# A change to a kernel

A Trainium2 kernel in raw Bass. Each change is traced through the code before it is run; then its result is given, and at the end why.

## The inputs

From the reference program:

~~~python
D_MODEL = 1024
BATCH = 1
SEQ = 256
DEPTH = 1
DEC_BATCH = 8
DEC_SEQ = 4
PAST_LEN = 256
PAGE_SIZE = 128
HEAD_DIM = 64
N_HEADS_MOBA = D_MODEL // (2 * HEAD_DIM)
N_HEADS_WIN = D_MODEL // (2 * HEAD_DIM)
MOBA_BLOCK = 256
MOBA_TOPK = 3
Q_CHUNK = 128
WIN_PATTERNS = ((128, 1), (512, 4), (2048, 16))
WIN_MAX = 2048
BAND_Q = 128
N_EXPERTS = 32
TOP_K = 4
D_EXPERT = D_MODEL
SWIGLU_LIMIT = 7.0
SWIGLU_ALPHA = 1.702
LN_EPS = 1e-5
RMS_EPS = 1e-6
ATTN_SCALE = HEAD_DIM ** -0.5
DN_ALPHA = (2 * DEPTH) ** 0.25
DN_BETA = (8 * DEPTH) ** -0.25
kernel_name = 'hybrid_moba_longnet_moe_step'
~~~

The reference program's inputs, by name, type and shape:

~~~text
x_prompt: float32 [1, 256, 1024]
x_sample: float32 [8, 4, 1024]
cache_k_moba: float32 [1, 20, 128, 8, 64]
cache_v_moba: float32 [1, 20, 128, 8, 64]
state_k_win: float32 [1, 8, 256, 8, 64]
state_v_win: float32 [1, 8, 256, 8, 64]
page_table: int32 [8, 2]
w_in: float32 [1, 1024, 3072]
gn_moba: float32 [1, 512]
gn_win: float32 [1, 512]
w_out: float32 [1, 1024, 1024]
ln1_g: float32 [1, 1024]
ln1_b: float32 [1, 1024]
w_router: float32 [1, 1024, 32]
b_router: float32 [1, 32]
w_gate_up: float32 [1, 32, 1024, 2048]
b_gate_up: float32 [1, 32, 2048]
w_down: float32 [1, 32, 1024, 1024]
b_down: float32 [1, 32, 1024]
ln2_g: float32 [1, 1024]
ln2_b: float32 [1, 1024]
~~~

## The kernel

This version passes the check below. Parts that the changes do not touch are left out, as marked.

~~~python
from contextlib import ExitStack
import numpy as np
import concourse.bass as bass
from concourse import mybir
F32 = mybir.dt.float32
I32 = mybir.dt.int32
U32 = mybir.dt.uint32
ALU = mybir.AluOpType
ACT = mybir.ActivationFunctionType
AXX = mybir.AxisListType.X
D = 1024
KC = D // 128
SEQ = 256
DB, DS = 8, 4
NS = DB * DS
T = SEQ + NS
TILES = ((0, 128), (128, 128), (256, NS))
H, HD = 8, 64
# ... lines 19 to 27 left out
SCALE = HD ** -0.5
LN_EPS, RMS_EPS = 1e-5, 1e-6
# ... lines 30 to 41 left out
A_DIST, A_MASK, A_SAMP = 0, 384, 384 * 3
SW = PAST + NS
A_END = A_SAMP + 4 * SW
def multiplicity(d):
    return sum((d % dil == 0) & (d <= win) for win, dil in PATTERNS)
def seen(d, group):
    n = (d >= 0) * (multiplicity(d) if group else 1)
    return np.where(n > 0, np.log(np.maximum(n, 1)), NEG).astype(np.float32)
def constant_tables():
    keep = np.zeros((128, C_END), np.float32)
    p = np.arange(128)
    keep[:, C_ID:C_ID + 128] = np.eye(128)
    keep[:, C_TRI:C_TRI + 128] = p[:, None] < p[None, :]
    keep[:, C_ONE:C_ONE + 128] = 1
    keep[:, C_IOTA:C_SEL] = np.arange(CHUNKS * SLOTS)
    for n in range(4):
        for e in range(2):
# ... lines 59 to 66 stand in the diff
        att[:, A_MASK + 384 * g:A_MASK + 384 * (g + 1)] = seen(d, g)
    b, h, q = p // NS, p // DS % H, p % DS
    for g in range(2):
        for quad in range(2):
            t = PAST + q[:, None]
            key = np.concatenate([np.arange(PAST), PAST + np.arange(NS) % DS])[None, :]
            dist = t - key
            s = seen(dist, g) - np.array(SLOPES)[h][:, None] * dist
            other = np.arange(NS)[None, :] // DS != 4 * quad + b[:, None]
            s[:, PAST:][other] = NEG
            at = A_SAMP + (2 * g + quad) * SW
            att[:, at:at + SW] = np.maximum(s, NEG)
    return keep, att
# ... lines 80 to 82 left out
    def on(self, ins, by=1):
# ... lines 84 to 86 left out
def build_layer(nc, x_prompt, x_sample, cache_k, cache_v, state_k, state_v, page_table, w_in, gn_moba,
                gn_win, w_out, ln1_g, ln1_b, w_router, b_router, w_gate_up, b_gate_up, w_down, b_down,
                ln2_g, ln2_b, keep_table, att_table,
# ... lines 90 to 93 left out
    def place(name, shape, at=None, dt=F32):
        size = 4 * int(np.prod(shape[1:]))
        if at is None:
            at = cursor[0]
            cursor[0] += size + (-size) % 32
        assert at + size <= nc.sbuf_usable_end, (name, at + size - nc.sbuf_usable_end)
        return nc.alloc_sbuf_tensor_at(name, shape, dt, offset=at)
# ... lines 101 to 107 left out
    outT = place("outT", [128, KC, T], at=acc_at)
    otS = place("otS", [128, 4, HD], at=acc_at + 9216)
# ... lines 110 to 120 left out
    share_at = cursor[0]
# ... lines 122 to 131 left out
    share_end = cursor[0]
    ring_at = cursor[0]
    ring = [place(f"ring{s}", [128, 4096]) for s in range(RING)]
    top_at = cursor[0]
    xtok = place("xtok", [128, D])
    ln_gs, ln_bs = place("ln_gs", [128, 256]), place("ln_bs", [128, 256])
    wrt = place("wrt", [128, KC, E], at=share_at)
    brt = place("brt", [128, E], at=share_at + 1024)
    mask3 = place("mask3", [128, 3, E], at=share_at + 1152)
    lg = place("lg", [128, 3, E], at=share_at + 1536)
# ... lines 142 to 148 stand in the diff
    headS = place("headS", [128, 2, 384])
    headPT = [place(f"headPT{i}", [128, 2, 384]) for i in range(2)]
    kstage = [None, place("kstage1", [128, G])]
    assert cursor[0] <= share_end
    bdn = place("bdn", [E, D], at=ybuf_at)
    combT = place("combT", [E, T], at=spread_at)
    at = [ring_at + 16384 * n for n in range(RING)]
    vring = [place("vring0", [128, 4, 2, G], at=at[0])] * 3 + [place("vring3", [128, 4, 2, G], at=at[5])]
    kT = [place(f"kT{m}", [128, 4, PAST], at=(at[6] + 24576 if m < 2 else at[1] - 8192) + 4096 * m) for m in range(KTURNED)]
    xT = place("xT", [128, KC, T], at=at[2])
    headPT.append(place("headPT2", [128, 2, 384], at=at[2] + 9216))
    sampPT = place("sampPT", [128, 2, 3, 128], at=at[2] + 12288)
    square = place("square", [128, SEQ], at=at[2] + 15360)
    qkT = place("qkT", [128, 16, T], at=at[3])
    vtok = place("vtok", [128, 3, 2, G], at=at[3] + 18432)
    kstage[0] = place("kstage0", [128, G], at=at[3] + 30720)
    kring = place("kring", [128, KRING, 2, G], at=at[5])
# ... lines 166 to 172 stand in the diff
    sampP = place("sampP", [128, SW])
    bank = [nc.alloc_psum_tensor(f"bank{i}", [128, 512], F32) for i in range(8)]
    names = """ident_in consts_in x_in0 x_in1 x_in2 pages_in w_in_landed0 w_in_landed1 w_in_landed2 wout_in0 wout_in1
# ... lines 176 to 182 stand in the diff
        hx_ready hx_last hx_turned hxT_ready routed logits_used expo_ready masks_ready
        weights_ready counted comb_turned combT_ready spread_down route_ready unit0 unit1 unit2 unit3 unit4
        unit5 unit6 unit7 unit_used first_in att_in blk_in gn_in bias_in bias_used picked gathered xtok_ready
        slots_turned xg_ready
        gate_up_done clipped sigmoided act_ready act_turned actT_ready pickw_turned spread_ready down_done
        y_ready mixed added y_varied y_rooted y_scaled y_centred y_gained hx_gained y_normed y_done y_moments y_shared
        sums_whole copies_out
        results_out dve_done pool_done dve_moe pass_added""".split()
    names += [f"half_in{u}" for u in range(10)]
    sems = {n: nc.alloc_semaphore(n) for n in names}
    S = type("Semaphores", (), sems)
# ... lines 194 to 220 left out
    def s_(c, n=1, rows=slice(0, 128)):
# ... lines 222 to 230 left out
    MSQ = {12: 0, 14: 1, 16: 2, 18: 3, 23: 4, 25: 5, 26: 6, 27: 7}
# ... lines 232 to 245 left out
    def mix_bank(n):
        return 6 if n in (5, 7) else 4
    def earlier_in_bank(n):
        return max([p for p in range(n) if mix_bank(p) == mix_bank(n)], default=None)
# ... lines 250 to 255 left out
    def pair_of(p):
        return slice(2 * p, 2 * p + 2) if isinstance(p, int) else bass.ds(p * 2, 2)
# ... lines 258 to 268 left out
    def further_passes(eng, more, none, first=lambda: None, last=lambda: None, otherwise=lambda: None):
# ... lines 270 to 289 left out
    def _(sp):
        for t, (t0, n) in enumerate(TILES):
            src = xp[t0:t0 + n, :] if t < 2 else xs
            sp.dma_start(hx[0:n, t, :], src).then_inc(x_in[t], 16)
# ... lines 294 to 301 left out
        def load_keys(m, ap_of, dst, sem):
            g, quad, b4 = key_jobs[m]
            b = 4 * quad + b4
# ... lines 305 to 322 left out
        def load_wout(quarter):
            c = slice(2 * quarter, 2 * quarter + 2)
# ... lines 325 to 334 left out
        for slot in range(1, SLOTS_P):
# ... lines 336 to 346 left out
        def load_unit(p, odd, u, to=None, sem=None):
            slot = slot_of(odd, u)
            dst = (ring[slot] if to is None else to)[:, :].rearrange("p (e n) -> p e n", e=2)
            if u < 8:
                src = w_gate_up[0, pair_of(p), 128 * u:128 * u + 128, :].rearrange("e p n -> p e n")
            else:
                v = 256 * (u - 8)
                src = w_down[0, pair_of(p), v:v + 256, :].rearrange("e (p c) n -> p e (c n)", c=2)
            sp.dma_start(dst, src).then_inc(unit_in[slot] if sem is None else sem, 16)
        def load_last_pair():
            p, m = PAIRS - 1, PAIRS // 2 - 1
            for u in range(8):
                unit_free(m, 1, u)
                dst = ring[slot_of(1, u)][:, :].rearrange("p (e k n) -> p e k n", e=2, k=2)
                k, c = 256 * (u % 4), slice(D * (u // 4), D * (u // 4) + D)
# ... lines 362 to 368 left out
            src = w_down[0, pair_of(p), 768:1024, :].rearrange("e (p c) n -> p e c n", c=2)
            for c in range(2):
                sp.dma_start(dst[:, :, c, :], src[:, :, c, :]).then_inc(half_in[8 + c], 16)
            sp.sem_inc(unit_in[slot_of(1, UNITS - 1)], 16)
        def load_bias(p):
            src = b_gate_up[0, pair_of(p), :].rearrange("e (n c) -> e n c", c=512)
            for n in range(4):
                sp.dma_start(bias_rows[32 * n:32 * n + 2, :], src[:, n, :]).then_inc(S.bias_in, 16)
# ... lines 377 to 390 left out
        sp.wait_ge(S.head_mixed, 5)
# ... lines 392 to 394 left out
        sp.wait_ge(S.head_mixed, 8)
        sp.dma_start(bdn[:, :], b_down[0]).then_inc(S.bdn_in, 16)
        sp.wait_ge(S.msq_done, 8)
# ... lines 398 to 411 left out
        for q in range(4):
            r, c = slice(NS * q, NS * q + NS), slice(256 * q, 256 * q + 256)
# ... lines 414 to 458 left out
        def store_half(t, half):
            c = slice(512 * half, 512 * half + 512)
# ... lines 461 to 476 left out
    def _(pool):
        state_rows = iter([(b, *sd) for b in range(DB) for sd in ((state_k, k_win_s), (state_v, v_win_s))])
        def copy_state(n):
            for _ in range(n):
                b, src, dst = next(state_rows)
                pool.dma_start(dst[0, b, 0:PAST].rearrange("s h d -> s (h d)"),
                               src[0, b].rearrange("s h d -> s (h d)")).then_inc(S.copies_out, 16)
        def block_queries(g):
            pool.wait_ge(S.proj_copied, copied_at(slot_of_tile(g, 0, 3)))
            for j in range(4):
                for half in range(2):
                    r = slice(64 * half, 64 * half + 64)
                    nc.gpsimd.tensor_copy(
                        qblk[r, g, :, j, 8 * j + 4 * half:8 * j + 4 * half + 4],
                        qkT[r, 8 * g + j, SEQ:T].rearrange("p (b q) -> p b q", b=DB)).then_inc(S.qblk_ready, 1)
# ... lines 492 to 531 left out
        def add_bias(x, t, gained, done, nth):
            n = TILES[t][1]
            for half in range(2):
                c = slice(512 * half, 512 * half + 512)
                pool.wait_ge(gained, 2 * nth + half + 1)
                nc.gpsimd.tensor_tensor(x[0:n, t, c], x[0:n, t, c], ln_b[0:n, c], ALU.add).then_inc(done, 1)
        pool.wait_ge(S.ln1_in, 32)
        for nth in range(2):
            add_bias(hx, ORDER[nth], S.hx_gained, S.hx_ready, nth)
# ... lines 541 to 543 left out
    def _(pe):
        def turn(out, in_):
            return nc.tensor.transpose(out, in_, ident[0:in_.shape[0], 0:in_.shape[0]])
        pe.wait_ge(S.ident_in, 16)
        for t, (t0, n) in enumerate(TILES):
            pe.wait_ge(x_in[t], 16)
            for k in range(KC):
                ins = turn(bank[k][:, t0:t0 + n], hx[0:n, t, 128 * k:128 * k + 128])
                if t == 2:
                    ins.then_inc(S.x_turned, 1)
        def project(slot):
# ... lines 555 to 566 left out
                                           start=(k == 0), stop=(k == KC - 1))
                else:
                    ins = nc.tensor.matmul(out[:, 0:256], xT[:, k, 128 * c:128 * c + 128], w[:, k, :],
                                           start=(k == 0), stop=(k == KC - 1))
            if kind == 2 and half == 1 and c == 1:
                for k in range(KC):
                    for n, blk in enumerate((b - 1, b)):
                        ins = nc.tensor.matmul(out[NS * n:NS * n + NS, 256:512], xT[:, k, SEQ:T], wblk[:, blk % 3, k, :],
                                               start=(k == 0), stop=(k == KC - 1), tile_position=(0, NS * n))
            ins.then_inc(S.projected, 1)
        def mean_squares(n):
# ... lines 578 to 585 stand in the diff
            if n:
                pe.wait_ge(S.probs_copied, 2 * n)
            for part in range(2):
                for r in range(2):
                    rows = slice(64 * r, 64 * r + 64)
                    q, k = qkT[rows, 8 * g + j, :], qkT[rows, 8 * g + 4 + j, :]
                    if part == 0:
                        nc.tensor.matmul(bank[2 + r][:, 0:256], q[:, 128:256], k[:, 0:256], start=True, stop=True)
                    else:
                        nc.tensor.matmul(bank[2 + r][:, 256:384], q[:, 0:128], k[:, 0:128], start=True,
                                         stop=True).then_inc(S.head_scored, 1)
        def turn_rows(i, slot):
# ... lines 598 to 603 left out
            if i == 3:
                pe.wait_ge(S.samp_taken, 3)
            for j in range(4):
                ins = turn(bank[5][0:rows, 128 * j:128 * j + 128], qkT[:, 8 * g + 4 + j, t0:t0 + rows])
            ins.then_inc(S.kv_turned, 1)
        def turn_keys(m, slot):
            pe.wait_ge(k_landed[m % KRING], 32 * (m // KRING + 1))
            for c in range(2):
# ... lines 612 to 615 left out
                for j in range(4):
                    ins = turn(bank[5 + c][:, 128 * j:128 * j + 128], kring[:, m % KRING, c, 128 * j:128 * j + 128])
                ins.then_inc(S.keys_turned, 1)
        def samp_scores(q):
            g, quad = divmod(q, 2)
            if q == 1:
                pe.wait_ge(S.samp_copied, 2)
            if q == 2:
                pe.wait_ge(S.samp_taken, 2)
# ... lines 625 to 630 left out
            for part in range(2):
                for j in range(4):
                    for b4 in range(4):
                        out = bank[7][32 * b4:32 * b4 + 32, 0:PAST] if part == 0 else bank[7][32 * b4:32 * b4 + 32, PAST:SW]
                        k = kT[(4 * q + b4) % KTURNED][:, j, :] if part == 0 else qkT[:, 8 * g + 4 + j, SEQ:T]
                        ins = nc.tensor.matmul(out, qblk[:, g, 4 * quad + b4, j, :], k, start=(j == 0), stop=(j == 3),
                                               tile_position=(0, 32 * b4))
            ins.then_inc(S.samp_scored, 1)
        def samp_turn(q):
            pe.wait_ge(S.samp_scaled, q + 1)
            turn(bank[7][:, 0:128], sampP[:, 0:128])
            turn(bank[7][:, 128:256], sampP[:, 128:256])
            turn(bank[7][0:NS, 256:384], sampP[:, 256:SW]).then_inc(S.samp_turned, 1)
        def samp_mix(q):
# ... lines 645 to 648 left out
            if q == 1:
                pe.wait_ge(S.samp_taken, 1)
# ... lines 651 to 654 left out
            for c in range(3):
                for b4 in range(4):
                    p = slice(32 * b4, 32 * b4 + 32)
                    lhs = sampPT[:, q % 2, c, p] if c < 2 else sampPT[0:NS, q % 2, 2, p]
                    rhs = vring[q][:, b4, c, :] if c < 2 else vtok[0:NS, 2, g, :]
                    ins = nc.tensor.matmul(out[p, :], lhs, rhs, start=(c == 0), stop=(c == 2),
                                           tile_position=(0, 32 * b4))
            ins.then_inc(S.samp_mixed, 1)
        def head_turn(n):
            for r in range(2):
                pe.wait_ge(S.head_scaled, 2 * n + r + 1)
                for c, at in enumerate((256, 0, 128)):
                    ins = turn(bank[2 + r][:, 128 * c:128 * c + 128], headS[:, r, at:at + 128])
                ins.then_inc(S.probs_turned, 1)
        def head_mix(n):
            g, j = divmod(n, 4)
            pe.wait_ge(S.probs_copied, 2 * n + 2)
            pe.wait_ge(S.vtok_ready, 6 * g + (2 if j < 2 else 4))
            p = earlier_in_bank(n)
            if p is not None:
                pe.wait_ge(S.msq_taken, p + 1)
# ... lines 676 to 682 stand in the diff
                    v = vtok[:, part, g, 64 * (2 * j + r):64 * (2 * j + r) + 64]
                    rows = slice(64 * r, 64 * r + 64)
                    if part == 0:
                        nc.tensor.matmul(out[rows, 0:256], v, P[:, r, 0:256], start=True, stop=False)
                    else:
                        ins = nc.tensor.matmul(out[rows, 128:256], v, P[:, r, 256:384], start=False, stop=True)
# ... lines 689 to 696 stand in the diff
            t0, rows = TILES[t]
            kw = {"tile_position": (0, NS * half)} if t == 2 else {}
            return nc.tensor.matmul(out_bank(t, half), outT[:, k, t0:t0 + rows], wout[:, k, 512 * half:512 * half + 512],
                                    start=(k == 0), stop=(k == KC - 1), **kw)
        def out_first(t, ks):
            for k in ks:
                for half in range(2):
# ... lines 704 to 710 stand in the diff
            if step == 25:
# ... lines 712 to 723 stand in the diff
            if slot < SLOTS_P:
                project(slot)
            else:
                out_part(slot)
# ... lines 728 to 734 stand in the diff
            if slot in KROWS:
                turn_rows(KROWS[slot], slot)
            if slot in KEY:
                turn_keys(KEY[slot], slot)
            if slot in SAMP_SCORE:
                samp_scores(SAMP_SCORE[slot])
            if slot in SAMP_TURN:
                samp_turn(SAMP_TURN[slot])
            if slot in SAMP_MIX:
                samp_mix(SAMP_MIX[slot])
            if slot in TURN:
# ... lines 746 to 753 stand in the diff
            for a in range(2):
                if nth < 2:
                    pe.wait_ge(S.hx_ready, 2 * nth + a + 1)
                else:
                    pe.wait_ge(S.hx_last, a + 1)
                if nth:
                    pe.wait_ge(S.hxT_ready, 2 * nth)
                for k in range(4 * a, 4 * a + 4):
                    ins = turn(bank[4 + 2 * a][:, 128 * (k % 4):128 * (k % 4) + rows], hx[0:rows, t, 128 * k:128 * k + 128])
                ins.then_inc(S.hx_turned, 1)
        def logits_product(nth):
            t = ORDER[nth]
            t0, rows = TILES[t]
            if nth == 0:
                pe.wait_ge(S.router_in, 32)
            for k in range(KC):
                if k % 4 == 0:
                    pe.wait_ge(S.hxT_ready, 2 * nth + k // 4 + 1)
                ins = nc.tensor.matmul(bank[LOGIT_BANK[nth]][0:rows, 0:E], outT[:, k, t0:t0 + rows], wrt[:, k, :],
                                       start=(k == 0), stop=(k == KC - 1))
            ins.then_inc(S.routed, 1)
        def keep_warm(n, tiles_done):
            pe.wait_ge(S.hx_varied, tiles_done)
            for _ in range(n):
# ... lines 778 to 784 stand in the diff
            ins.then_inc(S.attended, 1)
        pe.wait_ge(S.outT_scaled, 2)
        for k in range(4, KC):
            for half in range(2):
                ins = out_product(2, half, k)
        ins.then_inc(S.attended, 1)
        for k in range(4, KC):
            ins = out_product(1, 0, k)
        ins.then_inc(S.attended, 1)
        turn_hx(0)
# ... lines 795 to 815 left out
        def turn_comb():
            pe.wait_ge(S.weights_ready, 3)
            for t, (t0, rows) in enumerate(TILES):
                ins = turn(bank[4][0:E, t0:t0 + rows], comb[0:rows, t, :])
            ins.then_inc(S.comb_turned, 1)
        def add_biases():
# ... lines 822 to 831 left out
            for q in range(4):
                r, c = slice(NS * q, NS * q + NS), slice(256 * q, 256 * q + 256)
                nc.tensor.matmul(bank[4][r, 0:256], ident[0:NS, 0:NS], hx[0:NS, 2, c], start=True, stop=True,
                                 tile_position=(0, NS * q))
                ins = nc.tensor.matmul(bank[4][r, 256:512], combT[:, SEQ:T], bdn[:, c], start=True, stop=True,
                                       tile_position=(0, NS * q))
# ... lines 838 to 847 left out
        def turn_slots(i, a):
            pe.wait_ge(S.xtok_ready, i * 2 + 2)
            for k in range(4 * a, 4 * a + 4):
                ins = turn(bank[7 - a][:, 128 * (k % 4):128 * (k % 4) + 128], xtok[:, 128 * k:128 * k + 128])
# ... lines 852 to 872 left out
        def turn_weights(i, copied_before):
            pe.wait_ge(S.picked, i * 2 + 2)
            pe.wait_ge(S.xtok_ready, copied_before)
            for t, (t0, rows) in enumerate(TILES):
                ins = turn(bank[6][:, t0:t0 + rows], pickw[0:rows, t, :])
            ins.then_inc(S.pickw_turned, 1)
        def turn_act(i, copied_before, halves=(0, 1)):
            for a in halves:
# ... lines 881 to 885 left out
                for j in range(4 * a, 4 * a + 4):
                    f = 256 * (j // 2)
                    ins = turn(bank[7 - a][:, 128 * (j % 4):128 * (j % 4) + 128], up[:, f + j % 2:f + 256:2])
# ... lines 889 to 908 left out
        def mix_samples(out, start):
            for q in range(4):
                ins = nc.tensor.matmul(out[NS * q:NS * q + NS, 0:256], spread[:, SEQ:T],
                                       ybuf[:, 256 * q:256 * q + 256], start=start, stop=True,
                                       tile_position=(0, NS * q))
# ... lines 914 to 928 left out
        def begin_gate_up(i):
# ... lines 930 to 932 left out
            for n in range(4):
                r = slice(32 * n, 32 * n + 2)
                for e in range(2):
                    ins = nc.tensor.matmul(bank[n][64 * e:64 * e + 64, :],
                                           keep[r, C_SEL + SLOTS * e:C_SEL + SLOTS * (e + 1)],
                                           bias_rows[r, :], start=True, stop=False, tile_position=(32 * n, 64 * e))
# ... lines 939 to 1050 left out
                         stop=True).then_inc(S.y_shared, 1)
    @block.scalar
    def _(act):
        act.dma_start(ident, keep_table[:, C_ID:C_ID + 128]).then_inc(S.ident_in, 16)
        act.dma_start(page_sb[:, :], page_table.rearrange("b j -> (b j)").unsqueeze(0)).then_inc(S.pages_in, 16)
        act.dma_start(gn_rows[0:4, :], gn_moba.rearrange("a (k p) -> (a k) p", p=128)).then_inc(S.gn_in, 16)
        act.dma_start(gn_rows[4:8, :], gn_win.rearrange("a (k p) -> (a k) p", p=128)).then_inc(S.gn_in, 16)
        act.dma_start(keep[:, C_TRI:C_END], keep_table[:, C_TRI:C_END]).then_inc(S.consts_in, 16)
        def copy(out, in_, **kw):
            return nc.scalar.activation(out, in_, ACT.Copy, **kw)
        for k in range(1, KC, 2):
# ... lines 1062 to 1068 stand in the diff
            if i >= 2:
                act.wait_ge(k_stored[i % 2], stored_after(i))
            copy(kstage[i % 2][0:rows, :], bank[5][0:rows, :]).then_inc(S.kstage_ready, 1)
        def copy_keys(m):
            act.wait_ge(S.keys_turned, 2 * m + 1)
            if m >= KTURNED:
                act.wait_ge(S.samp_scored, (m - KTURNED) // 4 + 1)
            copy(kT[m % KTURNED][:, :, 0:128], bank[5][:, :].rearrange("p (j c) -> p j c", j=4)).then_inc(S.keys_copied_act, 1)
        def exponentials(n):
            for r in range(2):
                for t, cols in ((0, slice(256, 384)), (1, slice(0, 256))):
                    act.wait_ge(S.head_maxed, 4 * n + 2 * r + t + 1)
                    nc.scalar.activation(headS[:, r, cols], headS[:, r, cols], ACT.Exp, bias=s_(c_max + 4 * n + 2 * r + t),
# ... lines 1082 to 1086 left out
            nc.scalar.activation(sampP[:, :], sampS[:, :], ACT.Exp, bias=s_(c_smax + q),
                                 accum_out=s_(c_ssum + q)).then_inc(S.samp_exped, 1)
        def samp_probs(q):
            act.wait_ge(S.samp_turned, q + 1)
            if q >= 2:
                act.wait_ge(S.samp_mixed, q - 1)
            copy(sampPT[:, q % 2, 0:2, :], bank[7][:, 0:256].rearrange("p (c q) -> p c q", c=2)).then_inc(S.samp_copied, 1)
            copy(sampPT[0:NS, q % 2, 2, :], bank[7][0:NS, 256:384]).then_inc(S.samp_copied, 1)
        def squares(n):
            act.wait_ge(S.head_mixed, n + 1)
# ... lines 1097 to 1105 stand in the diff
        for slot in range(STEPS):
            if slot < SLOTS_P and not is_v(slot):
                b, c = divmod(slot, 2)
                g, kind, half = BLOCKS[b]
                act.wait_ge(S.projected, slot + 1)
                copy(qkT[:, 8 * g + 4 * kind + 2 * half + c, :], bank[slot % 2][:, 0:T]).then_inc(S.proj_copied, 1)
            if slot in KROWS:
                k_rows(KROWS[slot])
            if slot in KEY:
                copy_keys(KEY[slot])
# ... lines 1116 to 1119 left out
            if slot in SAMP_SCORE:
                samp_exponentials(SAMP_SCORE[slot])
            if slot in SAMP_TURN:
                samp_probs(SAMP_TURN[slot])
            if slot in TURN:
                n = TURN[slot]
                act.wait_ge(S.probs_turned, 2 * n + 1)
                if n >= 4:
                    act.wait_ge(S.head_mixed, n - 3)
                copy(headPT[n % 4][:, 0, :], bank[2][:, 0:384]).then_inc(S.probs_copied, 1)
# ... lines 1130 to 1142 stand in the diff
            nc.scalar.activation(mv[:, 1:2], mv[:, 1:2], ACT.Sqrt).then_inc(rooted, 1)
        def normalise(x, t, scaled, centred, nth):
            n = TILES[t][1]
            mv = s_(c_mv + 4 * t, 4, slice(0, n))
            act.wait_ge(scaled, nth + 1)
            for half in range(2):
                c = slice(512 * half, 512 * half + 512)
                nc.scalar.activation(x[0:n, t, c], x[0:n, t, c], ACT.Identity, bias=mv[:, 2:3],
                                     scale=mv[:, 1:2]).then_inc(centred, 1)
        def copy_turned(nth):
            t0, rows = TILES[ORDER[nth]]
            for a in range(2):
                act.wait_ge(S.hx_turned, 2 * nth + a + 1)
                copy(outT[:, 4 * a:4 * a + 4, t0:t0 + rows],
                     bank[4 + 2 * a][:, :].rearrange("p (k c) -> p k c", k=4)[:, :, 0:rows]).then_inc(S.hxT_ready, 1)
# ... lines 1158 to 1164 stand in the diff
        copy_turned(0)
        root(ORDER[2], S.hx_varied, S.hx_rooted, 2)
        copy_turned(1)
        copy_turned(2)
        act.wait_ge(S.logits_used, 3)
        nc.scalar.activation(s_(c_exp, 12), s_(c_diff, 12), ACT.Exp).then_inc(S.expo_ready, 1)
        def take_gathered(i):
            for a in range(2):
                act.wait_ge(S.gathered, i * 2 + (a + 1))
                copy(xtok[:, 512 * a:512 * a + 512], bank[6 + a][:, :]).then_inc(S.xtok_ready, 1)
# ... lines 1175 to 1178 left out
        def sigmoids(i, ns=range(4)):
            for n in ns:
                c = slice(256 * n, 256 * n + 256)
# ... lines 1182 to 1228 left out
        nc.scalar.activation(s_(c_junk), s_(c_junk), ACT.Sqrt)
        further_passes(act, more, none, first=take_lower, otherwise=take_lower)
        def root_y(nth, t, c):
            act.wait_ge(S.y_varied, nth + 1)
            nc.scalar.activation(s_(c_mv + 4 * t + c), s_(c_mv + 4 * t + c), ACT.Sqrt).then_inc(S.y_rooted, 1)
# ... lines 1234 to 1242 left out
    def _(dve):
        step = Count(S.dve_done)
        def link(ins):
            dve.wait_ge(step.sem, step.on(ins))
        V = nc.vector
# ... lines 1248 to 1263 left out
        def head_front(n):
            g, j = divmod(n, 4)
            for r in range(2):
                link(V.scalar_tensor_tensor(headB[:, r, :], att[:, A_DIST:A_DIST + 384], -SLOPES[2 * j + r],
                                            att[:, A_MASK + 384 * g:A_MASK + 384 * g + 384], ALU.mult, ALU.add))
# ... lines 1269 to 1271 left out
                link(V.scalar_tensor_tensor(headS[:, r, :], bank[2 + r][:, 0:384], SCALE, headB[:, r, :],
                                            ALU.mult, ALU.add))
                dve.sem_inc(S.head_summed, 1)
                for t, cols in ((0, slice(256, 384)), (1, slice(0, 256))):
                    V.tensor_reduce(s_(c_max + 4 * n + 2 * r + t), headS[:, r, cols], AXX, ALU.max,
                                    negate=True).then_inc(S.head_maxed, 1)
        def head_scale(n):
            for r in range(2):
                c = 4 * n + 2 * r
                dve.wait_ge(S.head_exped, c + 2)
                link(V.reciprocal(s_(c_rec + c, 2), s_(c_sum + c, 2)))
# ... lines 1283 to 1292 left out
        def samp_scale(q):
            dve.wait_ge(S.samp_exped, q + 1)
            link(V.reciprocal(s_(c_srec + q), s_(c_ssum + q)))
            V.tensor_scalar(sampP[:, :], sampP[:, :], s_(c_srec + q), None, ALU.mult).then_inc(S.samp_scaled, 1)
        def samp_sum(q):
# ... lines 1298 to 1300 left out
            V.scalar_tensor_tensor(sampS[:, :], bank[7][:, 0:SW], SCALE,
                                   att[:, A_SAMP + SW * q:A_SAMP + SW * (q + 1)], ALU.mult, ALU.add).then_inc(S.samp_summed, 1)
            dve.wait_ge(S.samp_summed, q + 1)
            V.tensor_reduce(s_(c_smax + q), sampS[:, :], AXX, ALU.max, negate=True).then_inc(S.samp_maxed, 1)
        def samp_take(q):
            dve.wait_ge(S.samp_mixed, q + 1)
            V.tensor_tensor(sampM[:, :].rearrange("p (h d) -> p h d", h=H),
                            bank[5 if q == 2 else 7][:, :].rearrange("p (h d) -> p h d", h=H), spread_over(heads, HD),
                            ALU.mult).then_inc(S.samp_taken, 1)
            dve.wait_ge(S.samp_taken, q + 1)
            link(V.tensor_reduce(otS[:, q, :], sampM[:, :].rearrange("p (h d) -> p d h", h=H), AXX, ALU.add))
        def take_out(n):
            dve.wait_ge(S.squared, n + 1)
            V.tensor_scalar(outT[:, n, 0:SEQ], bank[mix_bank(n)][:, 0:256], gnT[:, n:n + 1], None,
# ... lines 1315 to 1326 stand in the diff
            sq = sampM[:, 0:2 * HD].rearrange("p (q d) -> p q d", q=2)
            a = s_(c_sssq + 2 * g, 2)
            link(V.tensor_tensor(sq, o, o, ALU.mult))
            link(V.tensor_reduce(a, sq, AXX, ALU.add))
            V.tensor_scalar(a, a, 1.0 / HD, RMS_EPS, ALU.mult, ALU.add).then_inc(S.rms_summed, 1)
        def samp_norm(g):
            o, a = otS[:, 2 * g:2 * g + 2, :], s_(c_sssq + 2 * g, 2)
            dve.wait_ge(S.rms_rooted, g + 1)
            link(V.reciprocal(a, a))
            V.tensor_tensor(o, o, spread_over(a, HD), ALU.mult).then_inc(S.outs_normed, 1)
# ... lines 1337 to 1343 stand in the diff
            dve.wait_ge(step.sem, step.n)
            o = outT[:, 4 * g:4 * g + 4, SEQ:T]
            V.tensor_tensor(o, o, spread_over(gnT[:, 4 * g:4 * g + 4], NS), ALU.mult).then_inc(S.outT_scaled, 1)
        for slot in range(STEPS):
            if slot in TURN:
                head_scale(TURN[slot])
            if slot in SAMP_TURN:
                samp_scale(SAMP_TURN[slot])
            if slot < SLOTS_P and is_v(slot):
                v_rows(slot)
# ... lines 1354 to 1360 left out
            if slot in MSQ:
                take_squares(MSQ[slot])
# ... lines 1363 to 1367 left out
                samp_sum(SAMP_SCORE[slot])
            if slot in SAMP_MIX:
                samp_take(SAMP_MIX[slot])
            if slot in TURN:
                n = TURN[slot]
                dve.wait_ge(S.probs_turned, 2 * n + 2)
                if n >= 4:
                    dve.wait_ge(S.head_mixed, n - 3)
                V.tensor_copy(headPT[n % 4][:, 1, :], bank[3][:, 0:384]).then_inc(S.probs_copied, 1)
            if slot in MIX:
# ... lines 1378 to 1394 stand in the diff
            mv = s_(c_mv + 4 * t, 4, slice(0, n))
            link(V.bn_aggr(mv[:, 0:2], s_(c_stat + 12 * t, 12, slice(0, n)).rearrange("p (a c) -> p a c", a=2)))
            V.tensor_scalar(mv[:, 1:2], mv[:, 1:2], LN_EPS, None, ALU.add).then_inc(varied, 1)
        def scales(t, nth, rooted, scaled):
            mv = s_(c_mv + 4 * t, 4, slice(0, TILES[t][1]))
            dve.wait_ge(rooted, nth + 1)
            link(V.reciprocal(mv[:, 1:2], mv[:, 1:2]))
            V.scalar_tensor_tensor(mv[:, 2:3], mv[:, 0:1], -1.0, mv[:, 1:2], ALU.mult, ALU.mult).then_inc(scaled, 1)
        def gain(x, t, nth, centred, gained):
            n = TILES[t][1]
            for half in range(2):
                c = slice(512 * half, 512 * half + 512)
                dve.wait_ge(centred, 2 * nth + half + 1)
                V.tensor_tensor(x[0:n, t, c], x[0:n, t, c], ln_g[0:n, c], ALU.mult).then_inc(gained, 1)
        def statistics(nth, halves=(0, 1)):
            t = ORDER[nth]
            n = TILES[t][1]
            for half in halves:
# ... lines 1413 to 1415 left out
                c = slice(512 * half, 512 * half + 512)
                o = bank[2 * t + half][:, :] if t < 2 else (bank[5][0:NS, :], upper[:, :])[half]
                link(V.scalar_tensor_tensor(hx[0:n, t, c], hx[0:n, t, c], ALPHA, o, ALU.mult, ALU.add))
                link(V.bn_stats(s_(c_stat + 12 * t + 6 * half, 6, slice(0, n)), hx[0:n, t, c]))
# ... lines 1420 to 1425 left out
        def choose(nth):
            t = ORDER[nth]
            n = TILES[t][1]
            dve.wait_ge(S.routed, nth + 1)
            link(V.tensor_tensor(lg[0:n, t, :], bank[LOGIT_BANK[nth]][0:n, 0:E], brt[0:n, :], ALU.add))
# ... lines 1431 to 1437 left out
            V.tensor_reduce(mask3[:, t, :], chosen[:, t].rearrange("p k e -> p e k"), AXX, ALU.add).then_inc(S.masks_ready, 1)
            dve.wait_ge(S.masks_ready, nth + 1)
            link(V.tensor_scalar(posm[0:n, t, :], mask3[0:n, t, :], -4096.0, 4096.0, ALU.mult, ALU.add))
        def slot_numbers():
            dve.wait_ge(S.counted, 1)
            places = bank[3][:, 0:2 * E].rearrange("p (t e) -> p t e", t=2)
            step.on(V.tensor_tensor(posm[:, 0:2, :], posm[:, 0:2, :], places, ALU.add))
            step.on(V.tensor_tensor(posm[0:NS, 2, :], posm[0:NS, 2, :], bank[3][0:NS, 2 * E:3 * E], ALU.add))
            dve.wait_ge(step.sem, step.n)
        def weights():
            tot = s_(c_tot, 3)
            dve.wait_ge(S.expo_ready, 1)
            link(V.tensor_reduce(tot, expo, AXX, ALU.add))
            link(V.reciprocal(tot, tot))
# ... lines 1452 to 1455 left out
            for t in range(3):
                V.tensor_reduce(comb[:, t, :], weighted[:, t].rearrange("p k e -> p e k"), AXX,
                                ALU.add).then_inc(S.weights_ready, 1)
            dve.wait_ge(S.weights_ready, 3)
        def largest_counts():
            cnt = s_(c_cnt, 17, slice(0, 1))
# ... lines 1462 to 1480 left out
        link(V.reciprocal(mv[:, 1:2], mv[:, 1:2]))
        for half in range(2):
            c = slice(512 * half, 512 * half + 512)
            link(V.scalar_tensor_tensor(hx[:, 1, c], hx[:, 1, c], mv[:, 0:1], ln_g[:, c], ALU.subtract, ALU.mult))
            V.scalar_tensor_tensor(hx[:, 1, c], hx[:, 1, c], mv[:, 1:2], ln_b[:, c], ALU.mult, ALU.add).then_inc(S.hx_last, 1)
# ... lines 1486 to 1503 left out
        def swiglu(i, first=0, end=4):
            dve.wait_ge(S.act_turned, i * 2)
            for n in range(first, end + 1):
                if n < end:
                    c = slice(256 * n, 256 * n + 256)
# ... lines 1509 to 1513 left out
                    V.scalar_tensor_tensor(up[:, c], up[:, c], 1.0, gate[:, c], ALU.add, ALU.mult).then_inc(S.dve_moe, 1)
                if n > first:
                    c = slice(256 * n - 256, 256 * n)
# ... lines 1517 to 1519 left out
        def add_mixed(i):
            for j in range(5):
                t, half = divmod(j, 2)
                c = slice(512 * half, 512 * half + 512)
# ... lines 1524 to 1526 left out
                V.tensor_tensor(o, o, new, ALU.add).then_inc(S.added, 1)
        def start_sums():
            for j in range(4):
                t, half = divmod(j, 2)
                c = slice(512 * half, 512 * half + 512)
                dve.wait_ge(S.spread_down, j + 1)
                V.scalar_tensor_tensor(acc[:, t, c], hx[:, t, c], ALPHA, bank[4 + half][:, :],
                                       ALU.mult, ALU.add).then_inc(S.added, 1)
            dve.wait_ge(S.spread_down, 5)
            link(V.tensor_scalar(acc_s[:, :], bank[4][:, 0:256], ALPHA, None, ALU.mult))
            V.tensor_tensor(acc_s[:, :], acc_s[:, :], bank[4][:, 256:512], ALU.add).then_inc(S.added, 1)
# ... lines 1538 to 1581 left out
        def y_statistics(t, after):
# ... lines 1583 to 1587 left out
            V.tensor_scalar(mv[t][:, 1:2], mv[t][:, 1:2], LN_EPS, None, ALU.add).then_inc(S.y_varied, 1)
# ... lines 1589 to 1592 left out
        V.scalar_tensor_tensor(mv[2][:, 1:2], mv[2][:, 0:1], mv[2][:, 0:1], mv[2][:, 1:2], ALU.mult,
                               ALU.add).then_inc(S.y_moments, 1)
        dve.wait_ge(S.y_rooted, 1)
        link(V.reciprocal(mv[0][:, 1:2], mv[0][:, 1:2]))
# ... lines 1597 to 1602 left out
        V.tensor_scalar(mv[2][:, 0:1], mv[2][:, 0:1], -1.0, LN_EPS, ALU.mult, ALU.add).then_inc(S.y_varied, 1)
        dve.wait_ge(S.y_rooted, 2)
        link(V.reciprocal(mv[1][:, 1:2], mv[1][:, 1:2]))
        for half in range(2):
            c = slice(512 * half, 512 * half + 512)
# ... lines 1608 to 1610 left out
        link(V.reciprocal(mv[2][:, 0:1], mv[2][:, 0:1]))
        def gain_and_bias(out, sums, mean, rstd, g, b):
            link(V.scalar_tensor_tensor(out, sums, mean, g, ALU.subtract, ALU.mult))
            V.scalar_tensor_tensor(out, out, rstd, b, ALU.mult, ALU.add).then_inc(S.y_done, 1)
        gain_and_bias(acc_s[:, :], bank[6][:, 0:256], mv[2][:, 2:3], mv[2][:, 0:1], ln_gs[:, :], ln_bs[:, :])
        for half in range(2):
            c = slice(512 * half, 512 * half + 512)
# ... lines 1618 to 1622 left out
_OUTS = [(1, SEQ, D), (DB, DS, D), (1, 1, SEQ, H, HD), (1, 1, SEQ, H, HD), (1, DB, DS, H, HD), (1, DB, DS, H, HD),
         (1, 1, SEQ, H, HD), (1, 1, SEQ, H, HD), (1, DB, PAST + DS, H, HD), (1, DB, PAST + DS, H, HD)]
def kernel(**inputs):
# ... lines 1626 to 1629 left out
    keep_table, att_table = constant_tables()
    given = {name: inputs[name] for name in _INS} | {"keep_table": keep_table, "att_table": att_table}
    for name, a in given.items():
        a = np.ascontiguousarray(a)
# ... lines 1634 to 1640 left out
~~~

## The check

Each version is built for the chip and then run in the instruction-level simulator with its race detector on. The run must end, and the outputs must be finite and agree with the reference within bounds. A version can fail by a data race, a semaphore race, a deadlock, NaN or inf, wrong values, a read of memory that it has not written, or a refusal by the build. The simulator fills memory that was never written with NaN and refuses most reads of bytes that still belong to an earlier tile.

## Change 1, to the kernel above

~~~diff
--- before.py
+++ after.py
@@ -59,8 +59,11 @@
             keep[32 * n + e, C_SEL + e * SLOTS:C_SEL + (e + 1) * SLOTS] = 1
     keep[p, C_HEAD + p // DS % H] = 1
     keep[:, C_MEAN:C_MEAN + 128] = (p[:, None] % NS == p[None, :] % NS) * 0.25
-    att = np.zeros((128, A_END + 128), np.float32)
-    att[:, A_END:] = (p[:, None] // HD == p[None, :] // HD) / HD
+    att = np.zeros((128, A_END + 160), np.float32)
+    att[p, A_END + p // HD] = 1 / HD
+    for j in range(4):
+        for r in range(2):
+            att[32 * j + r, A_END + 32 + HD * r:A_END + 32 + HD * r + HD] = 1
     d = np.concatenate([128 + p[:, None] - np.arange(256), p[:, None] - np.arange(128)], 1)
     att[:, A_DIST:A_DIST + 384] = d
     for g in range(2):
@@ -142,7 +145,7 @@
     page_sb = place("page_sb", [1, 16], at=share_at + 1920, dt=I32)
     gn_rows = place("gn_rows", [KC, 128], at=share_at + 1984)
     gnT = place("gnT", [128, KC], at=share_at + 2496)
-    blk64 = place("blk64", [128, 128], at=share_at + 2560)
+    blk = place("blk", [128, 160], at=share_at + 2560)
     cursor[0] = share_at + 4096
     att = place("att", [128, A_END])
     headB = place("headB", [128, 2, 384])
@@ -166,7 +169,7 @@
     wblk = place("wblk", [128, 3, KC, 256], at=at[6])
     wout = place("wout", [128, KC, D], at=at[6])
     cursor[0] = top_at
-    msq = place("msq", [128, 4, SEQ])
+    msq = place("msq", [128, 2, SEQ])
     upper = place("upper", [NS, 512], at=top_at)
     headPT.append(place("headPT3", [128, 2, 384]))
     sampS = place("sampS", [128, SW])
@@ -176,7 +179,8 @@
         wout_in2 wout_in3 k_landed0 k_landed1 k_landed2 k_landed3 v_landed0 v_landed1 v_landed2 v_landed3 ln1_in
         router_in bdn_in ln2_in x_turned xT_even xT_odd projected proj_copied kv_turned vtok_ready kstage_ready
         k_stored0 k_stored1 gn_turned gn_ready head_scored head_summed head_maxed head_exped head_scaled probs_turned
-        probs_copied head_mixed out_taken squared msq_done msq_taken msq_rooted outT_ready
+        probs_copied head_mixed out_taken squared msq_done msq_taken msq_rooted msq_inverted
+        means_spread outT_ready
         keys_turned keys_copied_act keys_copied_dve samp_scored samp_summed samp_maxed samp_exped samp_scaled
         samp_turned samp_copied samp_mixed samp_taken qblk_ready rms_summed rms_rooted outs_normed
         outs_turned outT_scaled attended hx_varied hx_scaled hx_rooted upper_ready hx_centred
@@ -578,8 +582,19 @@
             pe.wait_ge(S.out_taken, n + 1)
             if n == 0:
                 pe.wait_ge(S.blk_in, 16)
-            nc.tensor.matmul(bank[mix_bank(n)][:, 256:512], blk64[:, :], square[:, :], start=True,
-                             stop=True).then_inc(S.msq_done, 1)
+            r = slice(32 * (n % 4), 32 * (n % 4) + 32)
+            nc.tensor.matmul(bank[mix_bank(n)][r, 256:512], blk[:, 0:32], square[:, :], start=True, stop=True,
+                             tile_position=(0, 32 * (n % 4))).then_inc(S.msq_done, 1)
+        def spread_means(g, pair):
+            pe.wait_ge(S.msq_inverted, g + 1)
+            if g == 0:
+                pe.wait_ge(S.outT_ready, pair)
+            out = bank[6 if g and pair else 4]
+            for c in range(2):
+                r = slice(64 * pair + 32 * c, 64 * pair + 32 * c + 32)
+                ins = nc.tensor.matmul(out[:, 256 * c:256 * c + 256], blk[r, 32:160], msq[r, g, :], start=True, stop=True,
+                                       tile_position=(64 * pair + 32 * c, 0))
+            ins.then_inc(S.means_spread, 1)
         def head_scores(n):
             g, j = divmod(n, 4)
             pe.wait_ge(S.proj_copied, copied_at(slot_of_tile(g, 1, j)))
@@ -676,7 +691,7 @@
             elif n:
                 pe.wait_ge(S.keys_copied_dve, 16)
             if n == 4:
-                pe.wait_ge(S.outT_scaled, 1)
+                pe.wait_ge(S.outT_ready, 2)
             out, P = bank[mix_bank(n)], headPT[n % 4]
             for part in range(2):
                 for r in range(2):
@@ -689,8 +704,12 @@
             ins.then_inc(S.head_mixed, 1)
         def turn_samples(g):
             pe.wait_ge(S.outs_normed, g + 1)
+            if g == 0:
+                pe.wait_ge(S.probs_copied, 16)
+            else:
+                pe.wait_ge(S.samp_taken, 4)
             for n in range(2):
-                turn(bank[4][0:64, 128 * n:128 * n + 128], otS[:, 2 * g + n, :]).then_inc(S.outs_turned, 1)
+                turn(bank[7 if g else 2][0:64, 128 * n:128 * n + 128], otS[:, 2 * g + n, :]).then_inc(S.outs_turned, 1)
         def out_bank(t, half):
             return bank[5][NS * half:NS * half + NS, :] if t == 2 else bank[2 * t + half][:, :]
         def out_product(t, half, k):
@@ -704,7 +723,7 @@
                     out_product(t, half, k)
         def out_part(step):
             if step == 24:
-                pe.wait_ge(S.outT_ready, 1)
+                pe.wait_ge(S.outT_ready, 2)
                 pe.wait_ge(S.vtok_ready, v_at(23))
                 pe.wait_ge(wout_in[0], 16)
                 out_first(0, (0, 1))
@@ -712,12 +731,16 @@
                 pe.wait_ge(wout_in[1], 16)
                 out_first(0, (2, 3))
             if step == 26:
-                pe.wait_ge(S.probs_copied, 16)
+                pe.wait_ge(S.outT_scaled, 1)
                 out_first(1, (0, 1))
             if step == 27:
-                out_first(1, (2, 3))
+                out_first(1, (2,))
+                mean_squares(7)
+                out_first(1, (3,))
             if step == 28:
-                pe.wait_ge(S.outT_scaled, 1)
+                for pair in range(2):
+                    spread_means(1, pair)
+                turn_samples(1)
                 pe.wait_ge(S.kstage_ready, 6)
                 out_first(2, range(4))
         for slot in range(STEPS):
@@ -728,7 +751,7 @@
             if slot == 1:
                 pe.wait_ge(S.gn_in, 32)
                 turn(bank[7][:, 0:KC], gn_rows[:, :]).then_inc(S.gn_turned, 1)
-            if slot in MSQ:
+            if slot in MSQ and slot < 27:
                 mean_squares(MSQ[slot])
             if slot in SCORE:
                 head_scores(SCORE[slot])
@@ -746,8 +769,10 @@
                 head_turn(TURN[slot])
             if slot in MIX:
                 head_mix(MIX[slot])
-            if slot in (20, 28):
-                turn_samples(0 if slot == 20 else 1)
+            if slot in (20, 21):
+                spread_means(0, slot - 20)
+            if slot == 25:
+                turn_samples(0)
         def turn_hx(nth):
             t = ORDER[nth]
             rows = TILES[t][1]
@@ -778,7 +803,7 @@
                 nc.tensor.matmul(bank[5][:, :], ident, keep[:, 0:512], start=True, stop=True)
         pe.wait_ge(wout_in[2], 16)
         pe.wait_ge(wout_in[3], 16)
-        pe.wait_ge(S.outT_ready, 3)
+        pe.wait_ge(S.outT_ready, 4)
         for half in range(2):
             for k in range(4, KC):
                 ins = out_product(0, half, k)
@@ -1062,7 +1087,7 @@
             act.wait_ge(S.x_turned, k + 1)
             copy(xT[:, k, :], bank[k][:, 0:T]).then_inc(S.xT_odd, 1)
         act.dma_start(att[:, :], att_table[:, 0:A_END]).then_inc(S.att_in, 16)
-        act.dma_start(blk64[:, :], att_table[:, A_END:A_END + 128]).then_inc(S.blk_in, 16)
+        act.dma_start(blk[:, :], att_table[:, A_END:A_END + 160]).then_inc(S.blk_in, 16)
         def k_rows(i):
             rows = TILES[i % 3][1]
             act.wait_ge(S.kv_turned, i + 1)
@@ -1097,9 +1122,9 @@
             if n:
                 act.wait_ge(S.msq_done, n)
             nc.scalar.activation(square[:, :], bank[mix_bank(n)][:, 0:256], ACT.Square).then_inc(S.squared, 1)
-        def root_means(taken, cols, nth):
-            act.wait_ge(S.msq_taken, taken)
-            nc.scalar.activation(msq[:, cols, :], msq[:, cols, :], ACT.Sqrt).then_inc(S.msq_rooted, 1)
+        def root_means(g):
+            act.wait_ge(S.msq_taken, 4 * g + 4)
+            nc.scalar.activation(msq[:, g, :], msq[:, g, :], ACT.Sqrt).then_inc(S.msq_rooted, 1)
         def root_samples(g):
             act.wait_ge(S.rms_summed, g + 1)
             nc.scalar.activation(s_(c_sssq + 2 * g, 2), s_(c_sssq + 2 * g, 2), ACT.Sqrt).then_inc(S.rms_rooted, 1)
@@ -1130,13 +1155,12 @@
             if slot in MIX:
                 squares(MIX[slot])
             if slot == 19:
-                root_means(4, slice(0, 4), 0)
+                root_means(0)
                 root_samples(0)
             if slot == 26:
-                root_means(6, slice(0, 2), 1)
+                root_samples(1)
             if slot == 27:
-                root_samples(1)
-                root_means(8, slice(2, 4), 2)
+                root_means(1)
         def root(t, varied, rooted, nth):
             mv = s_(c_mv + 4 * t, 4, slice(0, TILES[t][1]))
             act.wait_ge(varied, nth + 1)
@@ -1158,7 +1182,7 @@
         root(ORDER[0], S.hx_varied, S.hx_rooted, 0)
         normalise(hx, ORDER[0], S.hx_scaled, S.hx_centred, 0)
         act.wait_ge(S.attended, 3)
-        act.wait_ge(S.outT_ready, 3)
+        act.wait_ge(S.outT_ready, 4)
         copy(upper[:, :], bank[5][NS:2 * NS, :]).then_inc(S.upper_ready, 1)
         root(ORDER[1], S.hx_varied, S.hx_rooted, 1)
         normalise(hx, ORDER[1], S.hx_scaled, S.hx_centred, 1)
@@ -1315,12 +1339,15 @@
                             ALU.mult).then_inc(S.out_taken, 1)
         def take_squares(n):
             dve.wait_ge(S.msq_done, n + 1)
-            V.tensor_scalar(msq[:, n % 4, :], bank[mix_bank(n)][:, 256:512], RMS_EPS, None, ALU.add).then_inc(S.msq_taken, 1)
-        def scale_out(nth, n, count):
-            m = slice(n % 4, n % 4 + count)
-            dve.wait_ge(S.msq_rooted, nth + 1)
-            link(V.reciprocal(msq[:, m, :], msq[:, m, :]))
-            V.tensor_tensor(outT[:, n:n + count, 0:SEQ], outT[:, n:n + count, 0:SEQ], msq[:, m, :],
+            r = slice(32 * (n % 4), 32 * (n % 4) + 32)
+            V.tensor_scalar(msq[r, n // 4, :], bank[mix_bank(n)][r, 256:512], RMS_EPS, None, ALU.add).then_inc(S.msq_taken, 1)
+        def invert_means(g):
+            dve.wait_ge(S.msq_rooted, g + 1)
+            V.reciprocal(msq[:, g, :], msq[:, g, :]).then_inc(S.msq_inverted, 1)
+        def scale_out(g, pair):
+            dve.wait_ge(S.means_spread, 2 * g + pair + 1)
+            o = outT[:, 4 * g + 2 * pair:4 * g + 2 * pair + 2, 0:SEQ]
+            V.tensor_tensor(o, o, bank[6 if g and pair else 4][:, :].rearrange("p (c q) -> p c q", c=2),
                             ALU.mult).then_inc(S.outT_ready, 1)
         def samp_squares(g):
             o = otS[:, 2 * g:2 * g + 2, :]
@@ -1337,7 +1364,7 @@
         def samp_place(g):
             for quad in range(2):
                 dve.wait_ge(S.outs_turned, 2 * g + 2)
-                src = bank[4][0:64, 128 * quad:128 * quad + 128].rearrange("p (b j r q) -> p r j b q", b=4, j=4, r=2)
+                src = bank[7 if g else 2][0:64, 128 * quad:128 * quad + 128].rearrange("p (b j r q) -> p r j b q", b=4, j=4, r=2)
                 for r in range(2):
                     dst = outT[64 * r:64 * r + 64, 4 * g:4 * g + 4, SEQ + 16 * quad:SEQ + 16 * quad + 16]
                     step.on(V.tensor_copy(dst.rearrange("p j (b q) -> p j b q", b=4), src[:, r]))
@@ -1378,17 +1405,20 @@
                 take_out(MIX[slot])
             if slot == 19:
                 samp_squares(0)
-                scale_out(0, 0, 4)
+                invert_means(0)
                 samp_norm(0)
-            if slot == 20:
+            if slot in (20, 21):
+                scale_out(0, slot - 20)
+            if slot == 25:
                 samp_place(0)
             if slot == 26:
                 samp_squares(1)
+                samp_norm(1)
             if slot == 27:
-                scale_out(1, 4, 2)
-                samp_norm(1)
-                scale_out(2, 6, 2)
+                invert_means(1)
             if slot == 28:
+                for pair in range(2):
+                    scale_out(1, pair)
                 samp_place(1)
         def variance(t, varied):
             n = TILES[t][1]
~~~

### Trace

1. Hunks in order.
   - Tables: `att` grows to `A_END + 160`. Columns 0:32 hold 1/HD in column `p // HD`; columns 32:160 hold ones in rows `32j + r`.
   - `blk` [128,160] replaces `blk64` at `share_at + 2560`.
   - `msq` shrinks from 4 to 2 planes, which moves `headPT3`, `sampS` and `sampP` down 2048 bytes.
   - New semaphores are `msq_inverted` and `means_spread`.
   - PE: `mean_squares` writes one 32-row quadrant; `spread_means` is new, on banks 4 and 6.
   - `head_mix(4)` waits `outT_ready` 2. `turn_samples` moves to banks 2 and 7.
   - `out_part` waits and order change; `mean_squares(7)` moves inside step 27. Slots 20, 21 and 25 get new calls, and the final wait is `outT_ready` 4.
   - ACT: `root_means(g)` and a new order at slots 26 and 27. DVE: `take_squares`, `invert_means`, `scale_out` and `samp_place` change.

2. Space. `blk` takes 640 bytes, 2560 to 3200, below `share_at + 4096` where `att` begins. `gnT` ends at 2528. Space at the top shrinks, so no sum is needed.

3. Values. `blk[:, 0:32]` has 1/64 in column 0 for p<64 and in column 1 for the rest, so rows 32(n%4) and +1 of the result are the two head means and the other 30 rows are 0. For n=0, 5, 7 the rows begin at 0, 32, 96. `take_squares` adds 1e-6, giving finite roots and inverses near 1000 in the unused rows. In the spreading matmul those rows meet zero weights. Row `32j + r` has ones on columns 64r to 64r+63, so output partitions get the right head's inverse. Chunk order `2*pair + c` matches `outT[:, 4g+2pair+c]`. Values agree.

4. Are all bytes of `msq[:, g, :]` written before the Sqrt? `act.wait_ge(S.msq_taken, 4 * g + 4)` needs four takes, one per quadrant. Yes. The table load of `blk` is covered by `pe.wait_ge(S.blk_in, 16)` at n=0, ahead of every spread on the same queue.

5. Could the chain for g=0 deadlock? DVE slot 18 makes `msq_taken` 4; ACT slot 19 makes `msq_rooted` 1; DVE slot 19 makes `msq_inverted` 1; PE slot 20 spreads pair 0 (`means_spread` 1); DVE slot 20 makes `outT_ready` 1; PE slot 21 spreads pair 1; DVE slot 21 makes it 2. `head_mix(4)` needs 2 and must lie at slot 22 or later, since `head_mix` precedes the spread in a slot. The MIX table is left out. `MSQ[23]` is 4, which permits 22. No printed cycle.

6. The chain for g=1. PE step 27 issues `mean_squares(7)` in `out_part`, needing `out_taken` 8. The old call at slot 27 also stood before `head_mix`, so MIX of 7 is at 26 or earlier. DVE slot 27 takes 8, ACT slot 27 roots, DVE inverts to 2, PE step 28 spreads with `means_spread` 3 and 4, and `scale_out(1, pair)` waits 3 and 4. `turn_samples(1)` needs `outs_normed` 2 from DVE slot 26, whose root is ACT slot 26. It closes.

7. Bank 2 for `turn_samples(0)`: `pe.wait_ge(S.probs_copied, 16)` covers the last readers. `out_first(1, ...)` then waits `outT_scaled` 1, so DVE has finished reading bank 2. Bank 7 for g=1 is behind `samp_taken` 4. Later uses of banks 4 and 6 by `turn_hx` are behind `outT_ready` 4.

8. Aliases. `upper` lies over `msq` rows 0 to 31; its copy waits `outT_ready` 4, after both spreads. `ln_gs` and `ln_bs` (bytes 4096 to 6144 from `top_at`) now overlap `sampS` (5120 to 6272). The waits for those loads are partly left out. `samp_take(3)` precedes DVE slot 26's squares, so `sampS` is finished by PE slot 27, and `msq_done` 8 would cover it. Also `blk` is now read after `msq_done` 8, on which SP waits; whether a load into its bytes follows is in omitted lines, so it is left undecided.

9. DVE operands: `scale_out` reads one SBUF and one PSUM tensor, which is legal. `outT` written by `take_out` is ordered through `out_taken`, PE, and `means_spread`.

10. Now the two matmuls inside one `spread_means` call. `r = slice(64 * pair + 32 * c, ...)`, `tile_position=(64 * pair + 32 * c, 0)`, output `out[:, 256 * c:256 * c + 256]`.
   - For g=0, pair=0: c=0 uses array rows 0 to 31 and writes bank 4, all 128 partitions, columns 0:256. c=1 uses array rows 32 to 63 and writes the same bank 4, all four quadrants, columns 256:512.
   - For pair 1 the rows are 64 and 96, again one bank. For g=1 they are bank 4 twice, then bank 6 twice.
   - Does anything stand between c=0 and c=1? Only `ins.then_inc(S.means_spread, 1)` after the second; there is no wait between them.

11. Is PE queue order enough there? The Trainium skill's TensorE page says matmuls in distinct row groups run concurrently, starting about 4 ns apart. Its PSUM page says different row tiles may not access one bank at the same time, that software must order them, and that two such writes to one bank × quadrant raised PSUM_COLLISION even with different columns possible in a bank. In-order start and end does not separate their accesses. So queue order does not close this.

12. Do existing matmuls show the same pattern? `head_scores` uses rows 64r with `bank[2 + r]`, one bank per row tile. `begin_gate_up` uses `(32 * n, 64 * e)` with `bank[n]`, again one bank per row tile. `samp_mix` mixes K=128 with K=32 at row 0, which share row group 0. The new call is the first printed pair of disjoint row tiles in a single bank with nothing between.

13. Weighing. Values, semaphore counts and aliases close on the printed lines, apart from MIX and the SP loads. The open fault is the bank conflict of step 10. It is met at slot 20, on the first spread, before any output exists. The remaining doubt is whether the detector treats two TensorE row tiles as concurrent. The forecast is a PSUM bank conflict between the two spreading matmuls.

Verdict before the run: it fails with a data race (chance of passing: 38 in 100).

### Result

The version failed with a data race.

~~~text
PsumBankConflict: PSUM bank conflict (core 0): PE WRITE(bank4) and the earlier PE WRITE(bank4) both use PSUM bank 4, partitions 0-31, and nothing orders them: the earlier instruction is PE instruction #544 and engine PE is only synchronized with PE instructions through #491. PSUM collision: two Tensor Engine matmuls from different row tiles (stationary operands at SBUF partitions 0 and 32, tiling mode 32x128) write the same PSUM bank quadrant (partitions 0-127 and 0-127) without ordering. The PE array runs different row tiles of one tiling mode concurrently; on trn2 this is NRT error 1004 (PSUM_COLLISION) at 4 or more fp32 columns per matmul and silently wrong sums at 1-2 columns.
Prior Instruction I-2171 :  PE Matmult wait:S[outT_ready]>=0 out=[dt.float32@bank4_set:[[512, 128], [1, 256]]] in=[dt.float32@msq_121_set:[[512, 32], [1, 256]], dt.float32@blk_94_set+32:[[160, 32], [1, 128]]] start_tensor_calc=True stop_tensor_calc=True tile_size=(32, 128) tile_position=(0, 0) 
Current Instruction I-2172 :  PE Matmult out=[dt.float32@bank4_set+256:[[512, 128], [1, 256]]] in=[dt.float32@msq_121_set+16384:[[512, 32], [1, 256]], dt.float32@blk_94_set+5152:[[160, 32], [1, 128]]] start_tensor_calc=True stop_tensor_calc=True tile_size=(32, 128) tile_position=(32, 0)  update:S[means_spread]++1
~~~

## Trying a fix

Steps 10 and 11 found it: I-2171 and I-2172 are c=0 and c=1 of `spread_means(0, 0)`, row tiles 0 and 32, both in bank 4. PE must await c=0's completion before c=1. Step 8's overlaps also need SP's later loads held until the spreads end.

~~~diff
--- before.py
+++ after.py
@@ -400,4 +400,5 @@
         sp.dma_start(bdn[:, :], b_down[0]).then_inc(S.bdn_in, 16)
         sp.wait_ge(S.msq_done, 8)
+        sp.wait_ge(S.means_spread, 8)
         load_unit(0, 0, 3)
         sp.wait_ge(S.kv_turned, 6)
@@ -592,8 +593,9 @@
             out = bank[6 if g and pair else 4]
             for c in range(2):
+                if c:
+                    pe.wait_ge(S.means_spread, 4 * g + 2 * pair + 1)
                 r = slice(64 * pair + 32 * c, 64 * pair + 32 * c + 32)
-                ins = nc.tensor.matmul(out[:, 256 * c:256 * c + 256], blk[r, 32:160], msq[r, g, :], start=True, stop=True,
-                                       tile_position=(64 * pair + 32 * c, 0))
-            ins.then_inc(S.means_spread, 1)
+                nc.tensor.matmul(out[:, 256 * c:256 * c + 256], blk[r, 32:160], msq[r, g, :], start=True, stop=True,
+                                 tile_position=(64 * pair + 32 * c, 0)).then_inc(S.means_spread, 1)
         def head_scores(n):
             g, j = divmod(n, 4)
@@ -1346,5 +1348,5 @@
             V.reciprocal(msq[:, g, :], msq[:, g, :]).then_inc(S.msq_inverted, 1)
         def scale_out(g, pair):
-            dve.wait_ge(S.means_spread, 2 * g + pair + 1)
+            dve.wait_ge(S.means_spread, 4 * g + 2 * pair + 2)
             o = outT[:, 4 * g + 2 * pair:4 * g + 2 * pair + 2, 0:SEQ]
             V.tensor_tensor(o, o, bank[6 if g and pair else 4][:, :].rearrange("p (c q) -> p c q", c=2),
~~~

Each matmul now counts, so PE waits for 1, 3, 5 and 7 between halves and DVE for 2, 4, 6 and 8. `outT_ready` 1 orders the pairs of g=0; those of g=1 use separate banks. SP's wait for 8 covers the last reads of `blk` and of `sampS`. The new risk is a cycle if PE or ACT needs one of SP's left-out transfers behind that wait before the last spread. No printed line shows one; other hidden faults remain possible. Chance of passing: 77 in 100.

The patched version passed the check.

The run confirms that PE's wait between the halves, with the new counts, orders the two row tiles; the patched version was not run on a chip. This cures the fault and gives up the overlap of c=0 and c=1. "Step 8's overlaps also need" goes too far: it guesses at left-out loads. SP's added wait was not tested alone and may order more than needed.

## Why change 1 failed

The rule comes from the message and the Trainium skill's PSUM page: different row tiles may not access one bank at the same time, and software must order them. The vendor's rule on that page names the bank; the page's measurement and the message name one bank quadrant. TensorE queue order is not enough, and a different column range is no excuse.

Before the change, `blk64[:, :]` against `square[:, :]` contracted all 128 rows, so one full-height row tile did the work.

A chip would be harmed too: each matmul has 256 fp32 columns, and error 1004 is given for 4 or more. The failing version on a chip: not run.

The trace in hindsight. The verdict before the run was right. Steps 10 and 11 decided it, and step 13 placed it on the first spread at slot 20.

Step 11's "even with different columns possible in a bank" goes past the page. It reports disjoint columns for pairs of two engines, and for row tiles only counts of columns. The message supplies that point.

Step 13's "before any output exists" rested on left-out lines that order the state copies and row stores. Step 8's bound on `sampS` rested on left-out slot tables. Step 8 also lets both `ln_gs` and `ln_bs` overlap `sampS`: only `ln_bs` (5120 to 6144) does, while `ln_gs` (4096 to 5120) overlaps `headPT3` (2048 to 5120).

The result settles step 13's doubt about the detector. In the patched version SP also waits for the last spread, so the loads it issues after that wait come after the late read of `blk`. Whether that read was a fault without the wait is not run.

To carry over. When a TensorE change splits the contraction over row tiles, check that matmuls of different row tiles of one tiling mode do not write the same PSUM bank quadrant unless a wait for the completion of the earlier or an explicit drain stands between them; a separate bank for each row tile is the simple way. Disjoint columns and queue order do not separate them.
